# Short-convolution layer moved to token-major projections with on-chip transposes, plus a new schedule for the modulation sums

A Trainium2 kernel in raw Bass, reviewed for correctness before it was run.

## The reference

~~~python
import jax, jax.numpy as jnp
from jax import lax
import numpy as np
D_MODEL = 2048
BATCH = 1
SEQ = 256
DEPTH = 2
N_MIXERS = 2
N_HEADS = 16
HEAD_DIM = D_MODEL // N_HEADS
Q_BLOCK = 128
CONV_WIDTH = 3
D_FF = 4 * D_MODEL
N_MOD = 6
RMS_EPS = 1e-6
FORGET_BIAS_CENTER = 3.0
kernel_name = 'fox_shortconv_hybrid_adaln'
def rmsnorm(x, gain):
    xf = x.astype(jnp.float32)
    inv = lax.rsqrt(jnp.mean(xf * xf, axis=-1, keepdims=True) + RMS_EPS)
    return (xf * inv).astype(x.dtype) * gain
def modulate(h, shift, scale):
    return h * (1.0 + scale[:, None, :]) + shift[:, None, :]
def fox_attention(q, k, v, log_f):
    B, H, S, Dh = q.shape
    nb = S // Q_BLOCK
    F = jnp.cumsum(log_f.astype(jnp.float32), axis=-1)
    q_blocks = q.reshape(B, H, nb, Q_BLOCK, Dh).transpose(2, 0, 1, 3, 4)
    F_blocks = F.reshape(B, H, nb, Q_BLOCK).transpose(2, 0, 1, 3)
    k_pos = jnp.arange(S)
    scale = HEAD_DIM ** -0.5
    def one_block(args):
        blk, q_i, F_i = args
        s = jnp.einsum('bhqd,bhkd->bhqk', q_i, k).astype(jnp.float32) * scale
        s = s + F_i[..., :, None] - F[..., None, :]
        q_pos = blk * Q_BLOCK + jnp.arange(Q_BLOCK)
        causal = k_pos[None, :] <= q_pos[:, None]
        s = jnp.where(causal, s, -jnp.inf)
        p = jax.nn.softmax(s, axis=-1)
        return jnp.einsum('bhqk,bhkd->bhqd', p.astype(v.dtype), v)
    out = lax.map(one_block, (jnp.arange(nb), q_blocks, F_blocks))
    return out.transpose(1, 2, 0, 3, 4).reshape(B, H, S, Dh)
def fox_mixer(h, w_in, b_f, w_out):
    B, S, D = h.shape
    proj = h @ w_in
    q, k, v, f_logit = jnp.split(proj, [D, 2 * D, 3 * D], axis=-1)
    to_heads = lambda t: t.reshape(B, S, N_HEADS, HEAD_DIM).transpose(0, 2, 1, 3)
    log_f = jax.nn.log_sigmoid((f_logit + b_f).astype(jnp.float32)).transpose(0, 2, 1)
    o = fox_attention(to_heads(q), to_heads(k), to_heads(v), log_f)
    o = o.transpose(0, 2, 1, 3).reshape(B, S, D)
    return o @ w_out
def short_conv_mixer(h, w_in, conv_w, w_out):
    S = h.shape[1]
    proj = h @ w_in
    b_gate, c_gate, u = jnp.split(proj, 3, axis=-1)
    u = c_gate * u
    u_pad = jnp.pad(u, ((0, 0), (CONV_WIDTH - 1, 0), (0, 0)))
    y = sum(conv_w[tap] * u_pad[:, tap:tap + S, :] for tap in range(CONV_WIDTH))
    return (b_gate * y) @ w_out
def sq_relu_mlp(h, w_up, w_down):
    return jnp.square(jax.nn.relu(h @ w_up)) @ w_down
def setup_inputs(seed: int = 0) -> dict:
    key = jax.random.key(seed)
    ks = jax.random.split(key, 16)
    D = D_MODEL
    n_fox = (DEPTH + 1) // 2
    n_conv = DEPTH // 2
    nrm = lambda k, shape, fan_in, mult=1.0: jax.random.normal(k, shape, jnp.float32) * (mult * fan_in ** -0.5)
    return {
        'x': jax.random.normal(ks[0], (BATCH, SEQ, D), jnp.float32),
        'c': jax.random.normal(ks[1], (BATCH, D), jnp.float32),
        'ada_w': nrm(ks[2], (DEPTH, D, N_MOD * D), D, 0.5),
        'ada_b': 0.01 * jax.random.normal(ks[3], (DEPTH, N_MOD * D), jnp.float32),
        'norm_mix': 1.0 + 0.02 * jax.random.normal(ks[4], (DEPTH, D), jnp.float32),
        'norm_mlp': 1.0 + 0.02 * jax.random.normal(ks[5], (DEPTH, D), jnp.float32),
        'fox_w_in': nrm(ks[6], (n_fox, D, 3 * D + N_HEADS), D),
        'fox_b_f': FORGET_BIAS_CENTER + 0.1 * jax.random.normal(ks[7], (n_fox, N_HEADS), jnp.float32),
        'fox_w_out': nrm(ks[8], (n_fox, D, D), D),
        'conv_w_in': nrm(ks[9], (n_conv, D, 3 * D), D),
        'conv_w': nrm(ks[10], (n_conv, CONV_WIDTH, D), CONV_WIDTH),
        'conv_w_out': nrm(ks[11], (n_conv, D, D), D),
        'mlp_w_up': nrm(ks[12], (DEPTH, D, D_FF), D),
        'mlp_w_down': nrm(ks[13], (DEPTH, D_FF, D), D_FF),
        'final_norm': 1.0 + 0.02 * jax.random.normal(ks[14], (D,), jnp.float32),
    }
def reference(x, c, ada_w, ada_b, norm_mix, norm_mlp, fox_w_in, fox_b_f, fox_w_out,
              conv_w_in, conv_w, conv_w_out, mlp_w_up, mlp_w_down, final_norm):
    c_act = jax.nn.silu(c)
    for i in range(DEPTH):
        mod = c_act @ ada_w[i] + ada_b[i]
        sh_mix, sc_mix, g_mix, sh_mlp, sc_mlp, g_mlp = jnp.split(mod, N_MOD, axis=-1)
        h = modulate(rmsnorm(x, norm_mix[i]), sh_mix, sc_mix)
        j = i // N_MIXERS
        if i % N_MIXERS == 0:
            mix = fox_mixer(h, fox_w_in[j], fox_b_f[j], fox_w_out[j])
        else:
            mix = short_conv_mixer(h, conv_w_in[j], conv_w[j], conv_w_out[j])
        x = x + g_mix[:, None, :] * mix
        h = modulate(rmsnorm(x, norm_mlp[i]), sh_mlp, sc_mlp)
        x = x + g_mlp[:, None, :] * sq_relu_mlp(h, mlp_w_up[i], mlp_w_down[i])
    return rmsnorm(x, final_norm)
_drawn_inputs = setup_inputs
def setup_inputs(seed=0):
    import zlib
    import numpy as np
    out = dict(_drawn_inputs(seed))
    spreads = {}
    factors = {'norm_mix': 4.547, 'norm_mlp': 4.27, 'fox_b_f': 64.0, 'final_norm': 7.657}
    for name, (base, spread) in spreads.items():
        noise = np.random.default_rng([zlib.crc32(name.encode()), seed]).standard_normal(out[name].shape)
        drawn = base * np.exp(spread * noise) if base else spread * noise
        out[name] = __import__('jax').numpy.asarray(drawn.astype(out[name].dtype))
    for name, factor in factors.items():
        out[name] = (out[name] * factor).astype(out[name].dtype)
    return out
~~~

## The kernel before

This version passed the check below.

Parts that the change does not touch are left out, as marked.

~~~python
from contextlib import ExitStack
import concourse.bass as bass
from concourse import mybir
F32 = mybir.dt.float32
F32R = mybir.dt.float32r
ACT = mybir.ActivationFunctionType
ALU = mybir.AluOpType
AX = mybir.AxisListType
P = 128
D = 2048
T = 256
H = 16
DH = D // H
FF = 4 * D
NMOD = 6
EPS = 1e-6
SCALE = float(DH) ** -0.5
MASKED = -1.0e30
KC = D // P
TT = T // P
NU = 512
NB = NU // P
NG = D // NU
QK = 4
NQ = KC // QK
EK = 2
NE = KC // EK
WR = 4
SLICES = FF // D
VROWS = 96
U_QKV = 0
U_OUT0 = U_QKV + 3 * NG
U_MLP0 = U_OUT0 + NG
U_CONV = U_MLP0 + 2 * NG * SLICES
# ... lines 35 to 37 left out
PARTS = [(0, 0), (0, 1), (0, 2), (0, 3), (0, 4), (0, 5), (1, 0), (1, 1), (1, 3), (1, 2), (1, 4), (1, 5)]
SH_MIX0, SC_MIX0, _, SH_MLP0, SC_MLP0, _, SH_MIX1, SC_MIX1, SH_MLP1, _, SC_MLP1, _ = range(12)
GATE = {(0, 2): 0, (0, 5): 1, (1, 2): 2, (1, 5): 3}
A_START = 2 * NG
ADA = ([(b, n) for n in range(NG) for b in (SC_MIX0, SH_MIX0)]
       + [(b, n) for b in (3, 4, 2, 5, 6, 7, 8, 9, 10, 11) for n in range(NG)])
A_MLP0 = A_START + 3 * NG
A_CONV = A_MLP0 + 4 * NG
A_MLP1 = A_CONV + 2 * NG
A_END = A_MLP1 + NG
RING = 6
START_DVE = 3
DENSE = [2] * 8
LIGHT = [1] * 8
MOST = [2, 2, 2, 2, 2, 2, 1, 1]
HALF = [2, 1, 2, 1, 2, 1, 2, 1]
NONE = [0] * 8
def plan(counts):
    first, done, ends = [], 0, []
    for per_slot in counts:
        row = []
        for s in per_slot:
            row.append((done, done + s))
            done += s
            while len(ends) < done // KC:
                ends.append(len(first) * NE + len(row) - 1)
        first.append(row)
    return first, ends
PLAN_QKV = plan([NONE] + [DENSE, LIGHT] + [DENSE, DENSE, LIGHT] * 3 + [MOST, MOST, MOST, [2, 2, 2, 0, 0, 0, 0, 0]])
PLAN_SLICE = plan([NONE, HALF, HALF, HALF, HALF, LIGHT, LIGHT, NONE])
PLAN_CONV = plan([NONE, DENSE, [1] * 7 + [0]] + [HALF, DENSE, [1] * 7 + [0]] * 3)
def build(nc, x, c, ada_w, ada_b, norm_mix, norm_mlp, fox_w_in, fox_b_f, fox_w_out,
          conv_w_in, conv_w, conv_w_out, mlp_w_up, mlp_w_down, final_norm, out):
    ctx = ExitStack()
    with ctx:
        def sb(name, shape, dt=F32):
            return ctx.enter_context(nc.sbuf_tensor(name, shape, dt))
        def sem(name):
            return ctx.enter_context(nc.semaphore(name))
        def over(tensors):
            with ExitStack() as shared:
                return [shared.enter_context(nc.sbuf_tensor(*t)) for t in tensors]
        start_ring, xnT, vrow, upto, wf, wf_hi, wf_lo = over([
            ("start_ring", [P, RING, QK, NU], F32), ("xnT", [P, KC, T], F32), ("vrow", [VROWS, 4, P], F32),
            ("upto", [P, TT, T], F32), ("wf", [P, KC, H], F32), ("wf_hi", [P, KC, H], F32R), ("wf_lo", [P, KC, H], F32R)])
        _, nf_hi, nf_lo = over([("at_mid8", [P, RING, QK, NU], F32), ("nf_hi", [H, T], F32R), ("nf_lo", [H, T], F32R)])
        _, conv_b, conv_c, conv_u, _, gate = over([
            ("at_qs", [P, 2, QK, NU], F32), ("conv_b", [P, NB, T], F32), ("conv_c", [P, NB, T], F32),
            ("conv_u", [P, NB, T + 2], F32), ("to_vs", [P, 1016], F32), ("gate", [P, D], F32)])
        ada_raw = sb("ada_raw", [P, 2, QK, NU])
        qs = sb("qs", [P, NB, 2, T], F32R)
        ks = sb("ks", [P, NB, 2, T], F32R)
        vs = sb("vs", [P, TT, 2, NU], F32R)
        mid = sb("mid", [P, KC, 2, T], F32R)
        final_row, y = over([("final_row", [P, D], F32), ("y", [P, TT, D], F32)])
        h = sb("h", [P, KC, 2, T], F32R)
        nf_row, = over([("nf_row", [P, NB, T], F32R)])
        hb = sb("hb", [P, 2, EK, T])
        q_flat = qs[:, :, :, :].rearrange("p j s t -> p (j s t)")
        k_flat = ks[:, :, :, :].rearrange("p j s t -> p (j s t)")
        pa_hi, pa_lo = [q_flat[:, NB * T * i:NB * T * (i + 1)].rearrange("p (j t) -> p j t", j=NB) for i in range(2)]
        pb_hi, pb_lo = [k_flat[:, NB * P * i:NB * P * (i + 1)].rearrange("p (j t) -> p j t", j=NB) for i in range(2)]
        xr = sb("xr", [P, TT, D])
        raw = sb("raw", [P, NQ, QK, NU])
        w_hi = sb("w_hi", [P, WR, EK, NU], F32R)
        w_lo = sb("w_lo", [P, WR, EK, NU], F32R)
        acc = sb("acc", [P, 2, NU])
        scratch = sb("scratch", [P, 2, TT, NU])
        flat = scratch[:, :, :, :].rearrange("p s a n -> p (s a n)")
        prob0 = flat[:, 0:NB * P].rearrange("p (j t) -> p j t", j=NB)
        prob1 = flat[:, NB * P:NB * P * 3].rearrange("p (j t) -> p j t", j=NB)
        f_half, f_z, f_e, f_log = [flat[0:H, T * i:T * (i + 1)] for i in range(4)]
        conv_y = flat[:, 0:NB * T].rearrange("p (j t) -> p j t", j=NB)
        ident = sb("ident", [P, P])
        ident_r = sb("ident_r", [P, P], F32R)
        causal = sb("causal", [P, P], F32R)
        ones = sb("ones", [P, P])
        ones_r = sb("ones_r", [P, P], F32R)
        vcol = sb("vcol", [P, 4, VROWS])
        c_col = sb("c_col", [P, KC])
        ca = sb("ca", [P, KC])
        ce = sb("ce", [P, 2, KC])
        mod = sb("mod", [P, len(PARTS) * KC])
        gain = sb("gain", [P, KC])
        bf = sb("bf", [H, 1])
        log_f = sb("log_f", [P, TT, H])
        f_tok = sb("f_tok", [P, TT, H])
        row_max = sb("row_max", [P, TT, NB])
        exp_bias = sb("exp_bias", [P, TT, NB])
# ... lines 127 to 135 left out
        nf_dram = nc.dram_tensor("nf_dram", (2, H, T), F32, kind="Internal").ap()
        ps = ctx.enter_context(nc.psum_tensor("ps", [P, 8, NU], F32))
        SUM = 7
        MIX_GAIN = [vcol[:, 0, KC * (1 + l):KC * (2 + l)] for l in range(2)]
        MLP_GAIN = [vcol[:, 0, KC * (3 + l):KC * (4 + l)] for l in range(2)]
# ... lines 141 to 196 left out
        turned = sem("turned")
        pt_hi_ready = sem("pt_hi_ready")
        pt_ready = sem("pt_ready")
        pv_done = sem("pv_done")
        attn_hi = sem("attn_hi")
        attn_ready = sem("attn_ready")
        block0_done = sem("block0_done")
        gated0 = sem("gated0")
        added0 = sem("added0")
        added = sem("added")
        relu = sem("relu")
        relu2 = sem("relu2")
        hid_turned = sem("hid_turned")
        hid_hi = sem("hid_hi")
        hid_ready = sem("hid_ready")
        conv_zero = sem("conv_zero")
        conv_in = sem("conv_in")
        conv_tap = sem("conv_tap")
        conv_step = sem("conv_step")
        conv_gated = sem("conv_gated")
        conv_hi = sem("conv_hi")
        conv_ready = sem("conv_ready")
        final_step = sem("final_step")
        y_ready = [sem(f"y_ready{i}") for i in range(TT)]
        y_ready_act = [sem(f"y_ready_act{i}") for i in range(TT)]
        block = ctx.enter_context(nc.Block())
        def ds(start, size):
            return bass.ds(start, size)
        class Unit:
            def __init__(self, u, par, before):
                self.u, self.par, self.before = u, par, before
            def chan(self):
                return ps[:, 2 * self.par:2 * self.par + 2, :].rearrange("p b (j t) -> p (b j) t", t=T)
            def tok(self):
                return ps[:, 2 * self.par:2 * self.par + 2, :]
        def at(u):
            return Unit(u, u % 2, u // 2)
        def at_mlp(base, s, n):
            return Unit(base + 2 * NG * s + n, n % 2, base // 2 + NG * s + n // 2)
        def quarter(w, row0, q, col, width=NU):
            return w.rearrange("(k p) n -> p k n", p=P)[:, ds(row0 + QK * q, QK), ds(col, width)]
        def ada_quarter(i, q):
            b, n = ADA[i]
            layer, part = PARTS[b]
            return quarter(ada_w[layer], 0, q, D * part + NU * n)
        def cols(n):
            return slice(NU * n, NU * (n + 1))
        def sums_of(plan_, overrides={}):
            at_sum, at_store = {}, {}
            for i, end in enumerate(plan_[1]):
                s, t = overrides.get(i, (end + 4, end + 5))
                at_sum[s] = i
                at_store[t] = i
            return at_sum, at_store
        QKV_SUM, QKV_STORE = sums_of(PLAN_QKV, {2 * NG: (8 * 3 * NG + 5, 8 * 3 * NG + 6), 3 * NG - 1: (123, 123)})
        SLICE_SUM, SLICE_STORE = sums_of(PLAN_SLICE, {NG - 1: (58, 59)})
        CONV_SUM, CONV_STORE = sums_of(PLAN_CONV)
        @block.sync
        def _(sp):
            sp.dma_start(vrow[0:KC, 0, :], c.rearrange("b (k p) -> (b k) p", p=P)).then_inc(c_arrived, 16)
            def unit(u, w, row0, col, qs_=range(NQ), first=False):
                for q in qs_:
                    if not first:
                        sp.wait_ge(split_ready, NE * (u - 1) + 2 * q + 2)
                    sp.dma_start(raw[:, q], quarter(w, row0, q, col)).then_inc(raw_arrived[q], 16)
            for i in range(A_START):
                for q in range(NQ):
                    t = NQ * i + q
                    if t >= RING:
                        sp.wait_ge(start_steps, START_DVE * (t - RING + 1))
                        sp.wait_ge(start_used, t - RING + 1)
# ... lines 268 to 292 left out
        def _(pool):
            pool.memset(ident[:, :], 0.0).then_inc(const_ready, 1)
            pool.memset(ident_r[:, :].bitcast(F32), 0.0).then_inc(const_ready, 1)
            pool.memset(causal[:, :].bitcast(F32), 0.0).then_inc(const_ready, 1)
# ... lines 297 to 308 left out
            for t in range(NQ * (A_END - A_START)):
# ... lines 310 to 312 left out
                else:
                    pool.wait_ge(ada_steps, QK * (t - 1))
                pool.dma_start(ada_raw[:, t % 2], ada_quarter(A_START + t // NQ, t % NQ)).then_inc(ada_arrived[t % 2], 16)
                if t == 1:
# ... lines 317 to 319 left out
        def _(pe):
            mm = nc.tensor.matmul
            turn = nc.tensor.transpose
            def chan_pair(un, e, rhs):
# ... lines 324 to 333 left out
                return last
            def tok_pair(un, e, lhs, blocks=range(TT)):
                for kk in range(EK):
                    k = EK * e + kk
# ... lines 338 to 344 left out
                return last
            def pairs(un, src, multiply=chan_pair, ready=None, after=None, es=range(NE)):
                for e in es:
                    if e == 0 and not (isinstance(un.u, int) and un.u < 2):
                        pe.wait_ge(evacuated[un.par], un.before)
                    pe.wait_ge(split_ready, NE * un.u + e + 1)
                    if ready is not None:
                        ready(e)
                    multiply(un, e, src).then_inc(split_used, 1)
                    if after is not None and e in after:
                        after[e]()
            def by_block(un, src, ready=None, after=None):
                pairs(un, src, tok_pair, ready=ready, after=after, es=range(NE // 2))
                for e in range(NE // 2, NE):
# ... lines 359 to 363 left out
                for e in range(NE // 2, NE):
                    tok_pair(un, e, src, [1]).then_inc(split_used, 1)
            def ada_sum(i, slot, is_gate):
                pe.wait_ge(ada_steps, KC * (i - A_START + 1))
# ... lines 368 to 374 left out
                last.then_inc(ada_summed, 1)
            def sums(table, first, n, is_gate, extra=None):
                hooks = {}
                for e in range(NE):
# ... lines 379 to 460 left out
            def scores(g):
                pe.wait_ge(evacuated[(3 * g) % 2], (3 * g) // 2 + 1)
                pe.wait_ge(evacuated[(3 * g + 1) % 2], (3 * g + 1) // 2 + 1)
                pe.wait_ge(nf_arrived, 16 * (g + 1))
                pe.wait_ge(attn_ready, g)
# ... lines 466 to 485 left out
            def mix_values(g):
                u = 3 * g + 2
                pe.wait_ge(pt_ready, 2 * g + 2)
                pe.wait_ge(evacuated[u % 2], u // 2 + 1)
                for j in range(NB):
                    o = ps[:, 4 + j // 2, T * (j % 2):T * (j % 2 + 1)]
# ... lines 492 to 524 left out
            def norm(i):
                pe.wait_ge(mod_ready, (0, A_MLP0, A_CONV, A_MLP1)[i])
                turn_pair(i, 0, [0])
                turn_pair(i, 1, [0])
                turn_pair(i, 0, [1])
                turn_pair(i, 1, [1])
            def next_pair(i):
                return {e: (lambda e=e: turn_pair(i, e + 2)) for e in range(NE - 2)}
            def turn_hidden(n, hid):
# ... lines 534 to 546 left out
                    hooks = extra if first_ada is None else sums(SLICE_SUM, first_ada, n, lambda i: is_gate, extra)
                    if n < NG:
                        pairs(un, h, tok_pair, ready=h_chunks(norm_i) if norm_i is not None and n == 0 else None, after=hooks)
                        continue
                    ready = mid_chunks(hid_ready, NG * SLICES * l + NG * s) if n == NG else None
                    if n == 2 * NG - 1:
                        by_block(un, mid, after=hooks)
                    else:
                        pairs(un, mid, tok_pair, ready=ready, after=hooks)
            norm(1)
            mlp_slice(U_MLP0, 0, 0, A_MLP0, True, norm_i=1)
            with pe.Fori(1, SLICES - 1) as s:
                mlp_slice(U_MLP0, s, 0, A_MLP0 + NG * s)
            mlp_slice(U_MLP0, SLICES - 1, 0, A_MLP0 + NG * (SLICES - 1))
            norm(2)
            for i in range(3 * NG):
                pairs(at(U_CONV + i), h, ready=None if i else h_chunks(2),
                      after=sums(CONV_SUM, A_CONV, i, lambda i: i < NG, None if i else next_pair(2)))
            for n in range(NG):
                hooks = sums(CONV_SUM, A_CONV, 3 * NG + n, lambda i: i < NG)
                if n == NG - 1:
                    by_block(at(U_OUT1 + n), mid, after=hooks)
                else:
                    pairs(at(U_OUT1 + n), mid, tok_pair, ready=None if n else mid_chunks(conv_ready, 0), after=hooks)
            norm(3)
            mlp_slice(U_MLP1, 0, 1, A_MLP1, True, norm_i=3)
            with pe.Fori(1, SLICES - 1) as s:
                mlp_slice(U_MLP1, s, 1)
            mlp_slice(U_MLP1, SLICES - 1, 1)
        @block.scalar
        def _(act):
            op = nc.scalar.activation
            def split(u, i):
                e = (WR + i) % NE
                if e % 2 == 0:
                    act.wait_ge(raw_arrived[e // 2], 16 * (u + 1 + (WR + i) // NE))
                act.wait_ge(split_used, NE * u + i + 1)
                op(w_hi[:, e % WR], raw[:, e // 2, EK * (e % 2):EK * (e % 2 + 1)], ACT.Copy).then_inc(hi_ready, 1)
            def split_first(e):
                if e % 2 == 0:
                    act.wait_ge(raw_arrived[e // 2], 16)
                if e >= WR:
                    act.wait_ge(split_used, e - WR + 1)
                op(w_hi[:, e % WR], raw[:, e // 2, EK * (e % 2):EK * (e % 2 + 1)], ACT.Copy).then_inc(hi_ready, 1)
            def body(un, first=None, after=None, last=False):
                for i in range(NE):
# ... lines 593 to 614 left out
            act.wait_ge(c_step, 1)
            op(ce[:, 0, :], c_col[:, :], ACT.Exp, scale=-1.0).then_inc(c_exp, 1)
            def square(i, n, a):
                count = i * TT * NG + TT * n + a
                if count:
                    act.wait_ge(squared, count)
                op(hb[:, a, :, :].rearrange("p k t -> p (k t)"), xr[:, a, cols(n)], ACT.Square,
                   accum_out=ss[:, a, n:n + 1]).then_inc(squared, 1)
# ... lines 623 to 633 left out
            def scale_x(m):
# ... lines 635 to 637 left out
                for a in range(TT):
                    op(scratch[:, m % 2, a, :], xr[:, a, cols(m)], ACT.Copy, scale=inv[:, a:a + 1]).then_inc(x_scaled, 1)
            def copy_x(m):
                act.wait_ge(x_turned, m + 1)
                op(xnT[:, NB * m:NB * (m + 1), :],
                   ps[:, 2 + 2 * (m % 2):4 + 2 * (m % 2), :].rearrange("p b (j t) -> p (b j) t", t=T),
                   ACT.Copy).then_inc(x_copied, 1)
            scale_x(0)
            scale_x(1)
# ... lines 647 to 652 left out
            act.wait_ge(wf_arrived, 16)
            op(wf_hi[:, :, :], wf[:, :, :], ACT.Copy).then_inc(wf_split, 1)
            def high(i, e):
                act.wait_ge(mod_even, NE * i + e + 1)
                op(h[:, EK * e:EK * (e + 1), 0, :], hb[:, e % 2, :, :], ACT.Copy).then_inc(h_hi, 1)
            def start_pair(e):
                act.wait_ge(gain_ready, e // 2 + 1)
# ... lines 660 to 677 left out
            def forget_half():
                act.wait_ge(f_done, 1)
                op(f_half, ps[0:H, 4, T:2 * T], ACT.Copy).then_inc(f_act, 1)
            def forget_log():
                act.wait_ge(f_step, 2)
# ... lines 683 to 685 left out
            def forget_rows():
                act.wait_ge(f_done, 3)
                op(nf_hi[:, :], ps[0:H, 6, 0:T], ACT.Copy, scale=-1.0).then_inc(f_act, 1)
            def store_nf():
                act.wait_ge(f_rows, 1)
# ... lines 691 to 715 left out
            def round_qkv(u):
# ... lines 717 to 721 left out
                else:
                    act.wait_ge(pv_done, g)
                    op((qs, ks)[t][:, :, 0, :], un.chan(), ACT.Copy, scale=SCALE if t == 0 else 1.0).then_inc(qkv_hi, 1)
            for u in range(3 * NG):
                g, t = u // 3, u % 3
# ... lines 727 to 745 left out
            def square_after(i, r0, n, a):
                act.wait_ge(added, r0 + n + 1)
                square(i, n, a)
            def residual(un, n, r0, norm_i=None, after=None, last=False):
                hooks = dict(after or {})
                if norm_i is not None and n:
# ... lines 752 to 785 left out
            def scale0(i, m):
                act.wait_ge(inv_ready, TT * i + 1)
                if m >= 2:
                    act.wait_ge(h_turned, NE * (i - 1) + 2 * m - 2)
                op(scratch[:, m % 2, 0, :], xr[:, 0, cols(m)], ACT.Copy, scale=inv[:, 0:1]).then_inc(scaled0, 1)
            def norm_pair(i, e):
                shift = (0, SH_MLP0, SH_MIX1, SH_MLP1)[i]
# ... lines 793 to 810 left out
            def first_gate():
                round_attn(NG - 1)
                act.dma_start(gate[:, :], ada_b[0:1, 2 * D:3 * D].broadcast_to([P, D])).then_inc(gate_arrived, 16)
            for n in range(NG):
                residual(at(U_OUT0 + n), n, R_OUT0, 1,
                         None if n else {0: lambda: round_probs(NG - 1), 3: first_gate})
            def hidden(un, n, hid, n_added):
# ... lines 818 to 820 left out
                if n >= 2:
                    act.wait_ge(hid_turned, hid - 1)
                op(half, un.tok(), ACT.Relu).then_inc(evacuated[un.par], 1)
                act.wait_ge(evacuated[un.par], un.before + 1)
                op(half, half, ACT.Square).then_inc(relu2, 1)
            def round_hidden(n, hid):
                act.wait_ge(hid_turned, hid + 1)
                op(mid[:, NB * n:NB * (n + 1), 0, :], ps[:, 4:6, :].rearrange("p b (j t) -> p (b j) t", t=T),
                   ACT.Copy).then_inc(hid_hi, 1)
            def mlp_slice(base, s, l, norm_before=None, gate_part=None, norm_after=None, last=False):
                hid = SLICES * NG * l + NG * s
# ... lines 832 to 844 left out
                        final[3] = lambda: round_hidden(NG - 1, hid + NG - 1)
                    if last and n == 0:
                        final[0] = load_final
                    residual(at_mlp(base, s, NG + n), n, r0, norm_after, final, last=last and n == NG - 1)
            def load_final():
                act.dma_start(final_row[:, :], final_norm.rearrange("(o n) -> o n", o=1).broadcast_to([P, D])
                              ).then_inc(final_arrived, 16)
            mlp_slice(U_MLP0, 0, 0, norm_before=1, gate_part=5)
            with act.Fori(1, SLICES - 1) as s:
                mlp_slice(U_MLP0, s, 0)
            mlp_slice(U_MLP0, SLICES - 1, 0, norm_after=2)
            def conv_copy(i):
                un = at(U_CONV + i)
                g, t = i // 3, i % 3
                done(un)
                act.wait_ge(conv_ready, g)
                op((conv_b, conv_c)[t][:, :, :], un.chan(), ACT.Copy).then_inc(evacuated[un.par], 1)
            def conv_first_tap(g):
                act.wait_ge(conv_in, g + 1)
                act.wait_ge(conv_ready, g)
                for j in range(NB):
                    last = op(conv_y[:, j, :], conv_u[:, j, 0:T], ACT.Copy, scale=taps[:, NB * g + j:NB * g + j + 1])
                last.then_inc(conv_tap, 1)
            def conv_round(g):
                act.wait_ge(conv_gated, g + 1)
                op(mid[:, NB * g:NB * (g + 1), 0, :], conv_y, ACT.Copy).then_inc(conv_hi, 1)
            for i in range(3 * NG):
                g, t = i // 3, i % 3
                hooks = {}
                if i == 0:
                    hooks = rest_of_norm(2)
                    hooks[5] = lambda: load_gate(1, 2, R_OUT1)
                elif t == 0:
                    hooks[1] = lambda: conv_round(g - 1)
                hooks[7] = (lambda: conv_copy(i)) if t < 2 else (lambda: conv_first_tap(g))
                body(at(U_CONV + i), None, hooks)
            for n in range(NG):
                residual(at(U_OUT1 + n), n, R_OUT1, 3, None if n else {1: lambda: conv_round(NG - 1)})
            mlp_slice(U_MLP1, 0, 1, norm_before=3, gate_part=5)
            with act.Fori(1, SLICES - 1) as s:
                mlp_slice(U_MLP1, s, 1)
            mlp_slice(U_MLP1, SLICES - 1, 1, norm_after=4, last=True)
            for a in range(TT):
                act.wait_ge(inv_ready, TT * 4 + a + 1)
                act.wait_ge(final_step, NG - 1 + a + 1)
                op(y[:, a, D // 2:D], y[:, a, D // 2:D], ACT.Copy, scale=inv[:, a:a + 1]).then_inc(y_ready_act[a], 1)
                act.wait_ge(y_ready_act[a], 1)
                act.dma_start(out[0].rearrange("(a p) n -> p a n", p=P)[:, a, D // 2:D], y[:, a, D // 2:D]).then_inc(out_written, 16)
        @block.vector
        def _(dve):
            v = nc.vector
            def split(u, i):
                e = (WR + i) % NE
# ... lines 898 to 900 left out
            def split_first(e):
                split(-1, WR + e)
            def ada_step(k, slot, src, col, steps, count):
                if k == 0:
                    v.tensor_scalar(acc[:, slot, :], src, ca[:, col:col + 1], None, ALU.mult).then_inc(steps, 1)
                else:
                    dve.wait_ge(steps, count)
                    v.scalar_tensor_tensor(acc[:, slot, :], src, ca[:, col:col + 1], acc[:, slot, :],
                                           ALU.mult, ALU.add).then_inc(steps, 1)
            def ada(i0, steps):
                for step in range(*steps):
# ... lines 912 to 917 left out
                    ada_step(k, i % 2, ada_raw[:, q % 2, k % QK, :], k, ada_steps, KC * (i0 + i - A_START) + k)
            def store_columns(i, col, bank, summed):
                dve.wait_ge(*summed)
                v.tensor_tensor(mod[:, ds(col, NB)], ps[:, bank, 0:NB], bias_of(col), ALU.add).then_inc(mod_ready, 1)
            def bias_of(col):
                return ada_bias[:, ds(col, NB)]
            def ada_store(i, col):
                store_columns(i, col, SUM, (ada_summed, i - A_START + 1))
            def gate_store(i, n, n_gate):
                dve.wait_ge(ada_summed, i - A_START + 1)
                dve.wait_ge(gate_arrived, 16 * n_gate)
                v.tensor_tensor(gate[:, cols(n)], ps[:, SUM, :], gate[:, cols(n)], ALU.add).then_inc(mod_ready, 1)
            def body(un, first=None, after=None, steps=None, i0=0, last=False):
                for i in range(NE):
# ... lines 932 to 946 left out
            def inverse_rms(a, calls):
# ... lines 948 to 955 left out
                stat(v.tensor_scalar(root2[:, a], root2[:, a], -0.5, 1.5, ALU.mult, ALU.add))
                v.tensor_tensor(inv[:, a], root[:, a], root2[:, a], ALU.mult).then_inc(inv_ready, n)
            dve.wait_ge(c_turned, 1)
            v.tensor_copy(c_col[:, :], ps[:, 4, 0:KC]).then_inc(c_step, 1)
            dve.wait_ge(c_exp, 1)
            v.tensor_scalar(ce[:, 1, :], ce[:, 0, :], 1.0, None, ALU.add).then_inc(c_step, 1)
            dve.wait_ge(c_step, 2)
            v.reciprocal(ce[:, 0, :], ce[:, 1, :]).then_inc(c_step, 1)
            dve.wait_ge(c_step, 3)
            v.tensor_tensor(ca[:, :], c_col[:, :], ce[:, 0, :], ALU.mult).then_inc(c_step, 1)
            dve.wait_ge(c_step, 4)
            def start_tile(i, q):
# ... lines 968 to 974 left out
            def start_store(i):
                b, n = ADA[i]
                store_columns(i, KC * b + NB * n, 6 + i % 2, (start_summed, i + 1))
            def gain_of(i, n, scale, gains):
                c0 = slice(NB * n, NB * (n + 1)) if n is not None else slice(0, KC)
                v.scalar_tensor_tensor(gain[:, c0], mod[:, KC * scale + c0.start:KC * scale + c0.stop], 1.0, gains[:, c0],
                                       ALU.add, ALU.mult).then_inc(gain_ready, 1)
            def low(i, e):
                dve.wait_ge(h_hi, NE * i + e + 1)
# ... lines 984 to 1016 left out
            def forget_logits():
                dve.wait_ge(f_act, 1)
                v.scalar_tensor_tensor(f_z, ps[0:H, 4, 0:T], bf[:, 0:1], f_half, ALU.add, ALU.add).then_inc(f_step, 1)
                dve.wait_ge(f_step, 1)
                v.scalar_tensor_tensor(f_e, f_z, -1.0, f_z, ALU.mult, ALU.min).then_inc(f_step, 1)
# ... lines 1022 to 1123 left out
            def add_block(un, n, a, closed):
                tmp = scratch[:, n % 2, a, :]
                mult = v.tensor_tensor(tmp, ps[:, 2 * un.par + a, :], gate[:, cols(n)], ALU.mult)
                if a == 0:
                    mult.then_inc(gated0, 1)
                    dve.wait_ge(gated0, closed + 1)
                else:
                    mult.then_inc(evacuated[un.par], 1)
                    dve.wait_ge(evacuated[un.par], un.before + 1)
                v.tensor_tensor(xr[:, a, cols(n)], xr[:, a, cols(n)], tmp, ALU.add).then_inc(added0 if a == 0 else added, 1)
            def stats_early(i):
                dve.wait_ge(squared, TT * NG * i + TT * (NG - 1))
                stat(v.tensor_reduce(ss_part[:, :], ss[:, :, 0:NG - 1], AX.X, ALU.add))
                v.tensor_scalar(ss_part[:, :], ss_part[:, :], D * EPS, None, ALU.add).then_inc(stat_step, 1)
                stats[0] += 1
            def stats_block(i, a):
# ... lines 1140 to 1143 left out
            def scale1(i, m):
                dve.wait_ge(inv_ready, TT * i + 2)
                if m >= 2:
                    dve.wait_ge(h_turned, NE * (i - 1) + 2 * m - 2)
                v.tensor_scalar(scratch[:, m % 2, 1, :], xr[:, 1, cols(m)], inv[:, 1:2], None, ALU.mult).then_inc(scaled1, 1)
            def norm_pair(i, e):
                shift = (0, SH_MLP0, SH_MIX1, SH_MLP1)[i]
# ... lines 1151 to 1155 left out
                v.tensor_scalar(hb[:, e % 2, 1, :], ps[:, 5 + 2 * (e % 2), 0:T], gain[:, k:k + 1],
                                mod[:, KC * shift + k:KC * shift + k + 1], ALU.mult, ALU.add).then_inc(mod_odd, 1)
                low(i, e)
            def rest_of_norm(i):
# ... lines 1160 to 1166 left out
            def output(n):
                dve.wait_ge(final_arrived, 16)
                dve.wait_ge(added, R_MLP1 + NG * (SLICES - 1) + n + 1)
                v.tensor_tensor(y[:, :, cols(n)], xr[:, :, cols(n)],
                                final_row[:, cols(n)].rearrange("p (o n) -> p o n", o=1).broadcast_to([P, TT, NU]),
                                ALU.mult).then_inc(final_step, 1)
            def output_block(n, a):
                dve.wait_ge(*((added0, R_MLP1 // NG + SLICES), (added, R_MLP1 + NG * SLICES))[a])
                v.tensor_tensor(y[:, a, cols(n)], xr[:, a, cols(n)], final_row[:, cols(n)], ALU.mult).then_inc(final_step, 1)
            def output_scale(a):
                dve.wait_ge(inv_ready, TT * 4 + a + 1)
                v.tensor_scalar(y[:, a, 0:D // 2], y[:, a, 0:D // 2], inv[:, a:a + 1], None, ALU.mult).then_inc(y_ready[a], 1)
            def residual(un, n, r, norm_i=None, after=None, steps=None, i0=0, last=False):
                hooks = dict(after or {})
                if n < NG - 1:
# ... lines 1182 to 1249 left out
                        body(un, None, hooks, steps, i0)
                    else:
                        residual(un, n - NG, r, norm_after, hooks, steps, i0, last=last and n == 2 * NG - 1)
            def gate_of(layer, first):
                return lambda n: gate_store(first + n, n, GATE[(layer, 5)] + 1)
            mlp_slice(U_MLP0, 0, 0, A_MLP0, gate_of(0, A_MLP0), norm_before=1)
            with dve.Fori(1, SLICES - 1) as s:
                closed_of = lambda r: R_MLP0 // NG + s
                mlp_slice(U_MLP0, s, 0, A_MLP0 + NG * s,
                          lambda n: ada_store(A_MLP0 + NG * s + n, KC * SH_MIX1 + KC * (s - 1) + NB * n))
            mlp_slice(U_MLP0, SLICES - 1, 0, A_MLP0 + NG * (SLICES - 1),
                      lambda n: ada_store(A_MLP0 + NG * (SLICES - 1) + n, KC * SH_MLP1 + NB * n), norm_after=2)
            def conv_input(g):
                un = at(U_CONV + 3 * g + 2)
                done(un)
                dve.wait_ge(conv_zero, 1)
                dve.wait_ge(evacuated[1 - un.par], at(U_CONV + 3 * g + 1).before + 1)
                v.tensor_tensor(conv_u[:, :, 2:T + 2], conv_c[:, :, :], un.chan(), ALU.mult).then_inc(evacuated[un.par], 1)
                dve.wait_ge(evacuated[un.par], un.before + 1)
                v.memset(row_sum[:, :, :], 0.0).then_inc(conv_in, 1)
            def conv_taps(g):
                dve.wait_ge(conv_tap, g + 1)
                for tap in (1, 2):
                    for j in range(NB):
                        col = KC * tap + NB * g + j
                        v.scalar_tensor_tensor(conv_y[:, j, :], conv_u[:, j, tap:tap + T], taps[:, col:col + 1],
                                               conv_y[:, j, :], ALU.mult, ALU.add).then_inc(conv_step, 1)
                    dve.wait_ge(conv_step, 2 * NB * g + NB * tap)
                v.tensor_tensor(conv_y, conv_b[:, :, :], conv_y, ALU.mult).then_inc(conv_gated, 1)
            def conv_low(g):
                dve.wait_ge(conv_hi, g + 1)
                v.tensor_tensor(mid[:, NB * g:NB * (g + 1), 1, :], conv_y, mid[:, NB * g:NB * (g + 1), 0, :].bitcast(F32),
                                ALU.subtract).then_inc(conv_ready, 1)
            v.memset(conv_u[:, :, 0:2], 0.0).then_inc(conv_zero, 1)
            for i in range(3 * NG):
                g, t = i // 3, i % 3
                extra = {}
                if i == 0:
                    extra = rest_of_norm(2)
                elif t == 0:
                    extra = {0: lambda: conv_taps(g - 1), 2: lambda: conv_low(g - 1)}
                elif t == 2:
                    extra = {7: lambda: conv_input(g)}
                body(at(U_CONV + i), None, stores(CONV_STORE, i, conv_store, extra), PLAN_CONV[0][i], A_CONV)
            for n in range(NG):
                extra = None if n else {0: lambda: conv_taps(NG - 1), 2: lambda: conv_low(NG - 1)}
                residual(at(U_OUT1 + n), n, R_OUT1, 3, stores(CONV_STORE, 3 * NG + n, conv_store, extra))
            mlp_slice(U_MLP1, 0, 1, A_MLP1, gate_of(1, A_MLP1), norm_before=3)
            with dve.Fori(1, SLICES - 1) as s:
                closed_of = lambda r: R_MLP1 // NG + s
                mlp_slice(U_MLP1, s, 1)
            mlp_slice(U_MLP1, SLICES - 1, 1, norm_after=4, last=True)
_INS = ['x', 'c', 'ada_w', 'ada_b', 'norm_mix', 'norm_mlp', 'fox_w_in', 'fox_b_f', 'fox_w_out', 'conv_w_in',
        'conv_w', 'conv_w_out', 'mlp_w_up', 'mlp_w_down', 'final_norm']
def kernel(**inputs):
    import numpy as _np
    import concourse.bacc as _bacc
    from concourse import mybir as _mybir
    from concourse.bass_utils import run_bass_kernel_spmd as _run
    nc = _bacc.Bacc("TRN2", target_bir_lowering=False, num_devices=1)
    arrays, args = {}, []
    for name in _INS:
        a = _np.ascontiguousarray(inputs[name])
        arrays[f"in_{name}_dram"] = a
        args.append(nc.dram_tensor(f"in_{name}_dram", a.shape, _mybir.dt.from_np(a.dtype), kind="ExternalInput").ap())
    args.append(nc.dram_tensor("out_dram", (1, T, D), F32, kind="ExternalOutput").ap())
# ... lines 1316 to 1319 left out
~~~

## The change

The three input projections of the short convolution now run as token-major matmuls. The b gate and the product of c and u are turned to channel-major on TensorE through `conv_rows` into PSUM banks 4 and 5. The three taps read the turned product straight from PSUM: ScalarE applies the last tap over the full length, and VectorE adds the two earlier taps over shortened ranges, so no zero-padded copy is needed. The modulation matvecs are spread more evenly over the conv units, and their sums and stores follow two and three slots after the last step.

~~~diff
--- before.py
+++ after.py
@@ -64,9 +64,9 @@
         first.append(row)
     return first, ends
 PLAN_QKV = plan([NONE] + [DENSE, LIGHT] + [DENSE, DENSE, LIGHT] * 3 + [MOST, MOST, MOST, [2, 2, 2, 0, 0, 0, 0, 0]])
 PLAN_SLICE = plan([NONE, HALF, HALF, HALF, HALF, LIGHT, LIGHT, NONE])
-PLAN_CONV = plan([NONE, DENSE, [1] * 7 + [0]] + [HALF, DENSE, [1] * 7 + [0]] * 3)
+PLAN_CONV = plan([NONE, DENSE, [1] * 7 + [0]] + [MOST, MOST, [1] * 7 + [0]] * 3)
 def build(nc, x, c, ada_w, ada_b, norm_mix, norm_mlp, fox_w_in, fox_b_f, fox_w_out,
           conv_w_in, conv_w, conv_w_out, mlp_w_up, mlp_w_down, final_norm, out):
     ctx = ExitStack()
     with ctx:
@@ -80,11 +80,11 @@
         start_ring, xnT, vrow, upto, wf, wf_hi, wf_lo = over([
             ("start_ring", [P, RING, QK, NU], F32), ("xnT", [P, KC, T], F32), ("vrow", [VROWS, 4, P], F32),
             ("upto", [P, TT, T], F32), ("wf", [P, KC, H], F32), ("wf_hi", [P, KC, H], F32R), ("wf_lo", [P, KC, H], F32R)])
         _, nf_hi, nf_lo = over([("at_mid8", [P, RING, QK, NU], F32), ("nf_hi", [H, T], F32R), ("nf_lo", [H, T], F32R)])
-        _, conv_b, conv_c, conv_u, _, gate = over([
-            ("at_qs", [P, 2, QK, NU], F32), ("conv_b", [P, NB, T], F32), ("conv_c", [P, NB, T], F32),
-            ("conv_u", [P, NB, T + 2], F32), ("to_vs", [P, 1016], F32), ("gate", [P, D], F32)])
+        _, conv_b, conv_c, _, gate = over([
+            ("at_qs", [P, 2, QK, NU], F32), ("conv_b", [P, NB, T], F32), ("conv_c", [P, TT, NU], F32),
+            ("to_vs", [P, QK, NU], F32), ("gate", [P, D], F32)])
         ada_raw = sb("ada_raw", [P, 2, QK, NU])
         qs = sb("qs", [P, NB, 2, T], F32R)
         ks = sb("ks", [P, NB, 2, T], F32R)
         vs = sb("vs", [P, TT, 2, NU], F32R)
@@ -107,8 +107,9 @@
         prob0 = flat[:, 0:NB * P].rearrange("p (j t) -> p j t", j=NB)
         prob1 = flat[:, NB * P:NB * P * 3].rearrange("p (j t) -> p j t", j=NB)
         f_half, f_z, f_e, f_log = [flat[0:H, T * i:T * (i + 1)] for i in range(4)]
         conv_y = flat[:, 0:NB * T].rearrange("p (j t) -> p j t", j=NB)
+        conv_rows = scratch[:, 1, :, :]
         ident = sb("ident", [P, P])
         ident_r = sb("ident_r", [P, P], F32R)
         causal = sb("causal", [P, P], F32R)
         ones = sb("ones", [P, P])
@@ -208,10 +209,10 @@
         relu2 = sem("relu2")
         hid_turned = sem("hid_turned")
         hid_hi = sem("hid_hi")
         hid_ready = sem("hid_ready")
-        conv_zero = sem("conv_zero")
-        conv_in = sem("conv_in")
+        conv_turned = sem("conv_turned")
+        conv_gate_ready = sem("conv_gate_ready")
         conv_tap = sem("conv_tap")
         conv_step = sem("conv_step")
         conv_gated = sem("conv_gated")
         conv_hi = sem("conv_hi")
@@ -243,14 +244,14 @@
             return slice(NU * n, NU * (n + 1))
         def sums_of(plan_, overrides={}):
             at_sum, at_store = {}, {}
             for i, end in enumerate(plan_[1]):
-                s, t = overrides.get(i, (end + 4, end + 5))
+                s, t = overrides.get(i, (end + 2, end + 3))
                 at_sum[s] = i
                 at_store[t] = i
             return at_sum, at_store
         QKV_SUM, QKV_STORE = sums_of(PLAN_QKV, {2 * NG: (8 * 3 * NG + 5, 8 * 3 * NG + 6), 3 * NG - 1: (123, 123)})
-        SLICE_SUM, SLICE_STORE = sums_of(PLAN_SLICE, {NG - 1: (58, 59)})
+        SLICE_SUM, SLICE_STORE = sums_of(PLAN_SLICE)
         CONV_SUM, CONV_STORE = sums_of(PLAN_CONV)
         @block.sync
         def _(sp):
             sp.dma_start(vrow[0:KC, 0, :], c.rearrange("b (k p) -> (b k) p", p=P)).then_inc(c_arrived, 16)
@@ -558,13 +559,28 @@
             with pe.Fori(1, SLICES - 1) as s:
                 mlp_slice(U_MLP0, s, 0, A_MLP0 + NG * s)
             mlp_slice(U_MLP0, SLICES - 1, 0, A_MLP0 + NG * (SLICES - 1))
             norm(2)
+            def turn_conv(count):
+                un = at(U_CONV + 3 * (count // 2) + 2 * (count % 2))
+                pe.wait_ge(evacuated[un.par], un.before + 1)
+                for j in range(NB):
+                    for a in range(TT):
+                        last = turn(ps[:, 4 + j // 2, T * (j % 2) + P * a:T * (j % 2) + P * (a + 1)],
+                                    conv_rows[:, a, P * j:P * (j + 1)], ident[:, :])
+                last.then_inc(conv_turned, 1)
             for i in range(3 * NG):
-                pairs(at(U_CONV + i), h, ready=None if i else h_chunks(2),
-                      after=sums(CONV_SUM, A_CONV, i, lambda i: i < NG, None if i else next_pair(2)))
+                g, t = i // 3, i % 3
+                extra = next_pair(2) if i == 0 else None
+                if i and t == 0:
+                    extra = {1: lambda: turn_conv(2 * g - 1)}
+                elif t == 1:
+                    extra = {1: lambda: turn_conv(2 * g)}
+                pairs(at(U_CONV + i), h, tok_pair, ready=None if i else h_chunks(2),
+                      after=sums(CONV_SUM, A_CONV, i, lambda i: i < NG, extra))
             for n in range(NG):
-                hooks = sums(CONV_SUM, A_CONV, 3 * NG + n, lambda i: i < NG)
+                hooks = sums(CONV_SUM, A_CONV, 3 * NG + n, lambda i: i < NG,
+                             None if n else {1: lambda: turn_conv(2 * NG - 1)})
                 if n == NG - 1:
                     by_block(at(U_OUT1 + n), mid, after=hooks)
                 else:
                     pairs(at(U_OUT1 + n), mid, tok_pair, ready=None if n else mid_chunks(conv_ready, 0), after=hooks)
@@ -856,15 +872,27 @@
             def conv_copy(i):
                 un = at(U_CONV + i)
                 g, t = i // 3, i % 3
                 done(un)
-                act.wait_ge(conv_ready, g)
-                op((conv_b, conv_c)[t][:, :, :], un.chan(), ACT.Copy).then_inc(evacuated[un.par], 1)
-            def conv_first_tap(g):
-                act.wait_ge(conv_in, g + 1)
+                if t == 0:
+                    act.wait_ge(conv_turned, 2 * g)
+                    op(conv_rows, un.tok(), ACT.Copy).then_inc(evacuated[un.par], 1)
+                else:
+                    if g:
+                        before = at(U_CONV + 3 * g - 1)
+                        act.wait_ge(evacuated[before.par], before.before + 1)
+                    op(conv_c[:, :, :], un.tok(), ACT.Copy).then_inc(evacuated[un.par], 1)
+            def conv_copy_gate(g):
+                act.wait_ge(conv_turned, 2 * g + 1)
+                act.wait_ge(conv_gated, g)
+                op(conv_b[:, :, :], ps[:, 4:6, :].rearrange("p b (j t) -> p (b j) t", t=T), ACT.Copy
+                   ).then_inc(conv_gate_ready, 1)
+            def conv_last_tap(g):
+                act.wait_ge(conv_turned, 2 * g + 2)
                 act.wait_ge(conv_ready, g)
                 for j in range(NB):
-                    last = op(conv_y[:, j, :], conv_u[:, j, 0:T], ACT.Copy, scale=taps[:, NB * g + j:NB * g + j + 1])
+                    col = 2 * KC + NB * g + j
+                    last = op(conv_y[:, j, :], ps[:, 4 + j // 2, T * (j % 2):T * (j % 2 + 1)], ACT.Copy, scale=taps[:, col:col + 1])
                 last.then_inc(conv_tap, 1)
             def conv_round(g):
                 act.wait_ge(conv_gated, g + 1)
                 op(mid[:, NB * g:NB * (g + 1), 0, :], conv_y, ACT.Copy).then_inc(conv_hi, 1)
@@ -874,13 +902,17 @@
                 if i == 0:
                     hooks = rest_of_norm(2)
                     hooks[5] = lambda: load_gate(1, 2, R_OUT1)
                 elif t == 0:
-                    hooks[1] = lambda: conv_round(g - 1)
-                hooks[7] = (lambda: conv_copy(i)) if t < 2 else (lambda: conv_first_tap(g))
+                    hooks = {2: lambda: conv_last_tap(g - 1), 4: lambda: conv_round(g - 1)}
+                elif t == 1:
+                    hooks[2] = lambda: conv_copy_gate(g)
+                if t < 2:
+                    hooks[7] = lambda: conv_copy(i)
                 body(at(U_CONV + i), None, hooks)
             for n in range(NG):
-                residual(at(U_OUT1 + n), n, R_OUT1, 3, None if n else {1: lambda: conv_round(NG - 1)})
+                residual(at(U_OUT1 + n), n, R_OUT1, 3,
+                         None if n else {2: lambda: conv_last_tap(NG - 1), 4: lambda: conv_round(NG - 1)})
             mlp_slice(U_MLP1, 0, 1, norm_before=3, gate_part=5)
             with act.Fori(1, SLICES - 1) as s:
                 mlp_slice(U_MLP1, s, 1)
             mlp_slice(U_MLP1, SLICES - 1, 1, norm_after=4, last=True)
@@ -1261,39 +1293,39 @@
                       lambda n: ada_store(A_MLP0 + NG * (SLICES - 1) + n, KC * SH_MLP1 + NB * n), norm_after=2)
             def conv_input(g):
                 un = at(U_CONV + 3 * g + 2)
                 done(un)
-                dve.wait_ge(conv_zero, 1)
+                dve.wait_ge(conv_turned, 2 * g + 1)
                 dve.wait_ge(evacuated[1 - un.par], at(U_CONV + 3 * g + 1).before + 1)
-                v.tensor_tensor(conv_u[:, :, 2:T + 2], conv_c[:, :, :], un.chan(), ALU.mult).then_inc(evacuated[un.par], 1)
-                dve.wait_ge(evacuated[un.par], un.before + 1)
-                v.memset(row_sum[:, :, :], 0.0).then_inc(conv_in, 1)
+                v.tensor_tensor(conv_rows, conv_c[:, :, :], un.tok(), ALU.mult).then_inc(evacuated[un.par], 1)
             def conv_taps(g):
                 dve.wait_ge(conv_tap, g + 1)
-                for tap in (1, 2):
+                for tap in (1, 0):
+                    back = 2 - tap
                     for j in range(NB):
                         col = KC * tap + NB * g + j
-                        v.scalar_tensor_tensor(conv_y[:, j, :], conv_u[:, j, tap:tap + T], taps[:, col:col + 1],
-                                               conv_y[:, j, :], ALU.mult, ALU.add).then_inc(conv_step, 1)
-                    dve.wait_ge(conv_step, 2 * NB * g + NB * tap)
+                        v.scalar_tensor_tensor(conv_y[:, j, back:T], ps[:, 4 + j // 2, T * (j % 2):T * (j % 2 + 1) - back],
+                                               taps[:, col:col + 1], conv_y[:, j, back:T],
+                                               ALU.mult, ALU.add).then_inc(conv_step, 1)
+                    dve.wait_ge(conv_step, 2 * NB * g + NB * (2 - tap))
+                dve.wait_ge(conv_gate_ready, g + 1)
                 v.tensor_tensor(conv_y, conv_b[:, :, :], conv_y, ALU.mult).then_inc(conv_gated, 1)
             def conv_low(g):
                 dve.wait_ge(conv_hi, g + 1)
                 v.tensor_tensor(mid[:, NB * g:NB * (g + 1), 1, :], conv_y, mid[:, NB * g:NB * (g + 1), 0, :].bitcast(F32),
                                 ALU.subtract).then_inc(conv_ready, 1)
-            v.memset(conv_u[:, :, 0:2], 0.0).then_inc(conv_zero, 1)
             for i in range(3 * NG):
                 g, t = i // 3, i % 3
                 extra = {}
                 if i == 0:
                     extra = rest_of_norm(2)
                 elif t == 0:
-                    extra = {0: lambda: conv_taps(g - 1), 2: lambda: conv_low(g - 1)}
+                    extra = {2: lambda: conv_taps(g - 1), 4: lambda: conv_low(g - 1)}
                 elif t == 2:
                     extra = {7: lambda: conv_input(g)}
                 body(at(U_CONV + i), None, stores(CONV_STORE, i, conv_store, extra), PLAN_CONV[0][i], A_CONV)
             for n in range(NG):
-                extra = None if n else {0: lambda: conv_taps(NG - 1), 2: lambda: conv_low(NG - 1)}
+                extra = None if n else {2: lambda: conv_taps(NG - 1), 4: lambda: conv_low(NG - 1)}
                 residual(at(U_OUT1 + n), n, R_OUT1, 3, stores(CONV_STORE, 3 * NG + n, conv_store, extra))
             mlp_slice(U_MLP1, 0, 1, A_MLP1, gate_of(1, A_MLP1), norm_before=3)
             with dve.Fori(1, SLICES - 1) as s:
                 closed_of = lambda r: R_MLP1 // NG + s
~~~

## The check

The check is the build for the chip, then a run in the instruction-level simulator with its race detector on. The run must end, and the outputs must be finite and agree with the reference within bounds. The ways it can end:

A. it passes
B. a data race: two accesses to the same memory (SBUF, PSUM or DRAM) that nothing orders, a PSUM bank conflict among them
C. a semaphore race: a wait that different increments can meet, or an increment or clear that is not ordered with a wait and can change what the wait sees
D. deadlock or hang: instructions wait on each other for ever, whether the build finds the cycle, the simulator stops, or the run times out
E. NaN or inf turns up in an output or on the way
F. wrong values: finite, but they differ from the reference by more than the check allows
G. a read of memory that was never written or still holds another tile's data, or an access out of bounds
H. the build refuses the kernel: no space, an operand or instruction that the hardware rules do not allow, or a check of the builder such as low-precision accumulation
I. the chip stops the program with an error

## The review, before the run

**Overlay and shapes.** Before, `at_qs`+`conv_b`+`conv_c`+`conv_u`+`to_vs` took 16384+4096+4096+4128+4064 = 32768 bytes. Now it is 16384+4096+4096+8192 = 32768. `gate` therefore still lands on `vs`, and `conv_b` and `conv_c` lie on the dead `qs`. `conv_rows` is scratch half 1 and `conv_y` is half 0, so they are disjoint.

**`conv_rows`.** It has two writers (ScalarE for b, VectorE for c·u) and one reader (TensorE).
- `conv_copy` for t=0 waits `conv_turned >= 2*g`, so the previous product has been turned.
- `turn_conv(2g)` waits for the evacuation of unit 3g.
- `conv_input` waits `conv_turned, 2 * g + 1`.
- `turn_conv(2g+1)` waits for the evacuation of unit 3g+2.
- Eight increments in all match the largest wait, `2*g + 2` at g=3.
- In unit 0 the norm still uses scratch half 1. `done(un)` holds the first copy behind the last `turn_pair`, which TensorE issues after e=5.
- Residual n=1 reuses half 1 one unit after the last turn.

**PSUM banks 4 and 5.**
- `turn_conv(2g)` overwrites what the taps of g-1 read. The taps end in `conv_gated`. ScalarE waits for that in `conv_round(g-1)` at slot 4, and only then issues the slot 7 copy whose `evacuated` TensorE awaits.
- `turn_conv(2g+1)` overwrites what `conv_copy_gate(g)` read at slot 2 of unit 3g+1. `conv_input` waits for the evacuation of unit 3g+1, which ScalarE increments later in its in-order stream.
- ScalarE and VectorE never read these banks together, because `conv_taps` waits `conv_tap` and `conv_copy_gate` waits `conv_gated`.
- The norm's reads of banks 4 to 7 in unit 0 precede h chunk 7, which TensorE needs.
- The sums use bank 7, first at unit 2.

**Other buffers.**
- `conv_b` is rewritten after `conv_gated >= g` and read after `conv_gate_ready >= g+1`.
- `conv_c` is rewritten after the evacuation of unit 3g-1, which is its last read.
- `conv_y` is rewritten after `conv_ready >= g`.
- `conv_step` waits are 8g+4 and 8g+8, which equals the increments.
- Each unit still gives exactly one `evacuated` increment, ordered within its parity by the e=0 wait.

**Deadlock.** The splits may lead TensorE by four chunks. In unit 3g the order is turn after e=1, last tap and taps at slot 2, round and low at slot 4. Each wait points backwards. In the first output unit the last mid chunk should be needed at e=6 (its wait code is hidden). Slot 4 needs only chunk 4, so it can finish.

**Plans.** `MOST` is 14, so 14+14+7 = 35 per group, and the total is 16+7+105 = 128 = 8·16.
- Conv ends are 15, 28, 37, 50, 59, 73, 82, 94. Sums fall at 17, 30, 39, 52, 61, 75, 84, 96 and stores one slot later.
- No sum meets a `turn_conv` hook at e=1.
- Store 76 is unit 9 slot 4, the slot of `conv_low(2)`. `stores` must chain the two; its body is not shown, though it takes `extra` for this purpose.
- Slice ends are 18, 28, 39, 55. The last sum and store are 57 and 58, in slots 1 and 2 of the last unit. Both are ahead of the `by_block` split at e=4, so dropping the override is sound.
- QKV sums move two slots earlier. The gate overrides (101, 102) and (123, 123) stay. Every sum without an override waits on steps two slots back.

**Numerics and operands.** Tap 2 covers u[t]. Taps 1 and 0 use `back` 1 and 2 over `back:T`, which is the causal convolution with implicit zeros. The turned block at `T*(j%2) + P*a` matches the channel layout. Each VectorE instruction has one PSUM tensor. The `row_sum` memset that was removed served only to carry `conv_in`. The transposes are F32 into F32, and no precision split changes.

**Least trusted.** The merging of hooks at unit 9 slot 4, and the earlier QKV slots beside attention hooks that are not shown.

Chances: A 85, B 5, C 1, D 5, E 0.5, F 2, G 0.5, H 1, I 0.
Forecast: A

## The result

The version passed the check. It also gave the right result on a Trainium2 chip.

## An earlier try

An earlier version of this change deadlocked:

~~~text
DeadlockException: Deadlock detected!
simulate(): machine quiescent with 8 timeline(s) still parked — deadlock:
  core 0 I-1275: parked on SemWait { wait: SyncWait { sync_type: semaphore, id: 133, ant_name: Some("ada_steps"), wait_mode: sem_ge_imm, wait_value: Some(468), wait_reg: None }, receive_overhead_ns: 8 }
  core 0 I-13826: parked on SemWait { wait: SyncWait { sync_type: semaphore, id: 139, ant_name: Some("split_used"), wait_mode: sem_ge_imm, wait_value: Some(401), wait_reg: None }, receive_overhead_ns: 8 }
  core 0 I-13828: parked on DeviceAcquire { device: Engine { engine: Activation, component: WAIT_STAGE }, role: OTHER, parts: DeviceParts { mask: 65535, mode: 0 } }
  core 0 I-13830: parked on DeviceAcquire { device: Engine { engine: Activation, component: WAIT_STAGE }, role: OTHER, parts: DeviceParts { mask: 65535, mode: 0 } }
  core 0 I-17801: parked on SemWait { wait: SyncWait { sync_type: semaphore, id: 137, ant_name: Some("hi_ready"), wait_mode: sem_ge_imm, wait_value: Some(405), wait_reg: None }, receive_overhead_ns: 7 }
[cut]
~~~

From that version to this one:

~~~diff
--- before.py
+++ after.py
@@ -204,22 +204,20 @@
         block0_done = sem("block0_done")
         gated0 = sem("gated0")
         added0 = sem("added0")
         added = sem("added")
         relu = sem("relu")
         relu2 = sem("relu2")
         hid_turned = sem("hid_turned")
         hid_hi = sem("hid_hi")
         hid_ready = sem("hid_ready")
-        conv_gate = sem("conv_gate")
         conv_turned = sem("conv_turned")
         conv_gate_ready = sem("conv_gate_ready")
-        conv_in = sem("conv_in")
         conv_tap = sem("conv_tap")
         conv_step = sem("conv_step")
         conv_gated = sem("conv_gated")
         conv_hi = sem("conv_hi")
         conv_ready = sem("conv_ready")
         final_step = sem("final_step")
         y_ready = [sem(f"y_ready{i}") for i in range(TT)]
         y_ready_act = [sem(f"y_ready_act{i}") for i in range(TT)]
         block = ctx.enter_context(nc.Block())
@@ -557,22 +555,20 @@
                     else:
                         pairs(un, mid, tok_pair, ready=ready, after=hooks)
             norm(1)
             mlp_slice(U_MLP0, 0, 0, A_MLP0, True, norm_i=1)
             with pe.Fori(1, SLICES - 1) as s:
                 mlp_slice(U_MLP0, s, 0, A_MLP0 + NG * s)
             mlp_slice(U_MLP0, SLICES - 1, 0, A_MLP0 + NG * (SLICES - 1))
             norm(2)
             def turn_conv(count):
-                if count % 2 == 0:
-                    pe.wait_ge(conv_gate, count // 2 + 1)
-                else:
-                    pe.wait_ge(conv_in, count // 2 + 1)
+                un = at(U_CONV + 3 * (count // 2) + 2 * (count % 2))
+                pe.wait_ge(evacuated[un.par], un.before + 1)
                 for j in range(NB):
                     for a in range(TT):
                         last = turn(ps[:, 4 + j // 2, T * (j % 2) + P * a:T * (j % 2) + P * (a + 1)],
                                     conv_rows[:, a, P * j:P * (j + 1)], ident[:, :])
                 last.then_inc(conv_turned, 1)
             for i in range(3 * NG):
                 g, t = i // 3, i % 3
                 extra = next_pair(2) if i == 0 else None
                 if i and t == 0:
@@ -873,21 +869,23 @@
             with act.Fori(1, SLICES - 1) as s:
                 mlp_slice(U_MLP0, s, 0)
             mlp_slice(U_MLP0, SLICES - 1, 0, norm_after=2)
             def conv_copy(i):
                 un = at(U_CONV + i)
                 g, t = i // 3, i % 3
                 done(un)
                 if t == 0:
                     act.wait_ge(conv_turned, 2 * g)
-                    op(conv_rows, un.tok(), ACT.Copy).then_inc(conv_gate, 1)
-                else:
-                    act.wait_ge(conv_in, g)
+                    op(conv_rows, un.tok(), ACT.Copy).then_inc(evacuated[un.par], 1)
+                else:
+                    if g:
+                        before = at(U_CONV + 3 * g - 1)
+                        act.wait_ge(evacuated[before.par], before.before + 1)
                     op(conv_c[:, :, :], un.tok(), ACT.Copy).then_inc(evacuated[un.par], 1)
             def conv_copy_gate(g):
                 act.wait_ge(conv_turned, 2 * g + 1)
                 act.wait_ge(conv_gated, g)
                 op(conv_b[:, :, :], ps[:, 4:6, :].rearrange("p b (j t) -> p (b j) t", t=T), ACT.Copy
                    ).then_inc(conv_gate_ready, 1)
             def conv_last_tap(g):
                 act.wait_ge(conv_turned, 2 * g + 2)
                 act.wait_ge(conv_ready, g)
@@ -1292,19 +1290,19 @@
                 mlp_slice(U_MLP0, s, 0, A_MLP0 + NG * s,
                           lambda n: ada_store(A_MLP0 + NG * s + n, KC * SH_MIX1 + KC * (s - 1) + NB * n))
             mlp_slice(U_MLP0, SLICES - 1, 0, A_MLP0 + NG * (SLICES - 1),
                       lambda n: ada_store(A_MLP0 + NG * (SLICES - 1) + n, KC * SH_MLP1 + NB * n), norm_after=2)
             def conv_input(g):
                 un = at(U_CONV + 3 * g + 2)
                 done(un)
                 dve.wait_ge(conv_turned, 2 * g + 1)
                 dve.wait_ge(evacuated[1 - un.par], at(U_CONV + 3 * g + 1).before + 1)
-                v.tensor_tensor(conv_rows, conv_c[:, :, :], un.tok(), ALU.mult).then_inc(conv_in, 1)
+                v.tensor_tensor(conv_rows, conv_c[:, :, :], un.tok(), ALU.mult).then_inc(evacuated[un.par], 1)
             def conv_taps(g):
                 dve.wait_ge(conv_tap, g + 1)
                 for tap in (1, 0):
                     back = 2 - tap
                     for j in range(NB):
                         col = KC * tap + NB * g + j
                         v.scalar_tensor_tensor(conv_y[:, j, back:T], ps[:, 4 + j // 2, T * (j % 2):T * (j % 2 + 1) - back],
                                                taps[:, col:col + 1], conv_y[:, j, back:T],
                                                ALU.mult, ALU.add).then_inc(conv_step, 1)
~~~

## Why

**One `evacuated` increment per unit (the earlier try decides this).** U_CONV is 48, so conv units are 48 to 59, and unit u uses parity u % 2. Before its e=0 product, TensorE waits `evacuated[un.par], un.before`. For unit 50 that means parity 0 at 25, and the 25th even unit is unit 48.

In the earlier try, `conv_copy` for t=0 incremented `conv_gate` and `conv_input` incremented `conv_in`, neither of them `evacuated`.

In code order, ScalarE passes `conv_copy(0)` at slot 7 of unit 48, before anything in unit 50. TensorE then runs unit 49 and comes to unit 50, e=0. The holder had therefore already gone by without the increment. Parity 0 stood at 24, and the next possible increment lay in unit 52.

The printed waits fit:
- `split_used` 401 is 8·50+1, which is ScalarE at slot 0 of unit 50.
- `hi_ready` 405 is four chunks further on, as a VectorE split of that slot would need.
- `ada_steps` 468 is 4·117, which is the loads for t=118. The finished sums account for 448 steps and unit 49 adds 16, so the count was near 464.

TensorE's own line is not among those printed; its place is inferred from these numbers. The version that passed differs only in the signals: both operations now increment `evacuated[un.par]`, and the waits follow. ScalarE and VectorE share each counter. Their increments stay in order because unit u starts only after unit u−2 is evacuated.

**`conv_rows`, one buffer for two values.** ScalarE writes b, TensorE turns it, VectorE writes c·u, and TensorE turns that. `act.wait_ge(conv_turned, 2 * g)` and `dve.wait_ge(conv_turned, 2 * g + 1)` guard the rewrites. `turn_conv` waits for the evacuation of exactly the unit that filled the buffer. Both repeat an order that other waits already give: for g above 0, `conv_last_tap(g - 1)` waits `conv_turned >= 2*g` earlier in ScalarE's stream, and the evacuation of unit 3g+1, which `conv_input` also awaits, follows `conv_copy_gate(g)`'s wait for `2*g + 1`.

**Banks 4 and 5.** `turn_conv(2g)` has no direct wait on the taps that read these banks. One order runs through ScalarE's queue. `conv_taps(0)` ends in `conv_gated`; `conv_round(0)` waits for it at slot 4 of unit 51; `conv_copy(3)` follows at slot 7 and brings `evacuated[1]` to 26. `turn_conv(2)` in unit 52 waits for that 26. Moving `conv_round` behind slot 7 would break this path, though not surely the order (not run): `conv_taps` also waits for `conv_step` before VectorE goes on to the splits for unit 52, and TensorE waits `split_ready` before that unit's products; the body of VectorE's split is left out. The other turn is held by `conv_input`, which waits for unit 3g+1, evacuated after `conv_copy_gate` in the same ScalarE stream.

**Taps.** Tap 2 goes first because it alone writes all T columns of `conv_y`. Taps 1 and 0 add over `back:T` from a source shortened by `back`, which is the causal zero padding. `conv_step` waits of 8g+4 and 8g+8 separate dependent VectorE operations. "VectorE: DVE Perf Modes" in the Trainium skill says program order alone does not make such a read safe.

**Plans and sums.** The new conv plan still totals 128 steps. A sum two slots after its last step closes no cycle through the splits: VectorE's split at slot `end` needs TensorE's product of chunk `end`, which TensorE has finished. The waits of hooks in earlier slots need their own check. A sum placed two or more slots before its own end slot would close a cycle (not run).

**Not settled.** The bodies of `body`, `stores`, `done` and `mid_chunks` are left out. That hooks sharing a slot are chained, and that the last conv group is ready in time in unit 60, rests on the pass. No run shows how much slack the chosen slots have.

## On a chip

The run on a Trainium2 chip gave the right result, so little is left open for these inputs. By "PSUM — Partial Sum Buffer" in the Trainium skill, two engines in one bank and quadrant at the same time raise an error or return wrong data; what keeps them apart in banks 4 and 5 is the code's waits, among them `conv_turned`, `conv_tap`, `conv_gated` and `evacuated`. The chip run by itself shows nothing of behaviour under other timing.

## The review in hindsight

The forecast was right. The step that decided it is "Each unit still gives exactly one `evacuated` increment, ordered within its parity by the e=0 wait." The earlier try deadlocked on exactly that count, so this was the place that most needed closing.

The review gave it one clause without numbers, while its least-trusted places were the merged hooks at unit 9 slot 4 and the earlier QKV slots. Counting unit 48 as the 25th increment of parity 0, needed by unit 50, would have shown how much hangs on that line.

The indirect order on banks 4 and 5, through `conv_round` and the slot 7 copy, was traced correctly, and the plan ends and the hook collision at slot 76 were worked out with the right numbers.

## What to carry to other kernels

When the consumer of a recycled buffer is replaced, list every unit that uses the buffer and check that each still gives the release count which the producer's next wait expects. A new semaphore that names the same event does not feed the old counter, and the hang may appear only when the buffer comes round again, here two units later. In a deadlock report, divide the wait values by the increments per unit: the parked engines can then point to one unit and slot.
